# A change to a kernel

A Trainium2 kernel in Tile. Each change is traced through the code before it is run; then its result is given, and at the end why.

## The inputs

From the reference program:

~~~python
D_MODEL = 1024
BATCH = 1
SEQ = 2048
DEPTH = 2
N_A_LAYERS = DEPTH // 2
N_B_LAYERS = DEPTH - N_A_LAYERS
SSM_EXPAND = 2
D_INNER = SSM_EXPAND * D_MODEL
SSM_HEAD_DIM = 64
SSM_HEADS = D_INNER // SSM_HEAD_DIM
SSM_GROUPS = 4
SSM_STATE = 128
CONV_WIDTH = 4
CHUNK = 256
CONV_DIM = D_INNER + 2 * SSM_GROUPS * SSM_STATE
SSM_IN_DIM = D_INNER + CONV_DIM + SSM_HEADS
MLA_HEADS = 16
QK_NOPE = 64
QK_ROPE = 32
V_HEAD = 64
Q_LORA = 384
KV_LORA = 256
ROPE_BASE = 10000.0
Q_BLOCK = 128
MLA_IN_DIM = Q_LORA + MLA_HEADS * V_HEAD
EPS = 1e-6
kernel_name = "yoco_mamba2_mla_hybrid"
~~~

The reference program's inputs, by name, type and shape:

~~~text
x: float32 [1, 2048, 1024]
positions: int32 [1, 2048]
g_pre: float32 [2, 1024]
ssm_w_in: float32 [1, 1024, 5152]
ssm_conv_w: float32 [1, 4, 3072]
ssm_conv_b: float32 [1, 3072]
ssm_dt_bias: float32 [1, 32]
ssm_A_log: float32 [1, 32]
ssm_D: float32 [1, 32]
ssm_g_out: float32 [1, 2048]
ssm_w_out: float32 [1, 2048, 1024]
kv_g_in: float32 [1024]
kv_w_down: float32 [1024, 288]
kv_g_latent: float32 [256]
kv_w_up: float32 [256, 2048]
mla_w_in: float32 [1, 1024, 1408]
mla_g_q: float32 [1, 384]
mla_w_uq: float32 [1, 384, 1536]
mla_w_out: float32 [1, 1024, 1024]
g_final: float32 [1024]
~~~

## The kernel

This version passes the check below. Parts that the changes do not touch are left out, as marked.

~~~python
import heapq
from collections import deque
from contextlib import ExitStack
import numpy as np
import concourse.bass as bass
import concourse.tile as tile
from concourse import mybir
from concourse._compat import with_exitstack
F32 = mybir.dt.float32
F32R = mybir.dt.float32r
BF16 = mybir.dt.bfloat16
F16 = mybir.dt.float16
# ... lines 13 to 18 left out
P = 128
T = 2048
D = 1024
DI = 2048
G = 4
H = 32
NH = 16
EPS = 1e-6
TB = 512
NB = T // TB
KD = D // P
# ... lines 30 to 34 left out
SZ = 4
EV0 = ['big', 'Xp', 'big', 'Sp', 'wsp']
EV1 = ['big', 'yT', 'Xp', 'big', 'Sp']
# ... lines 38 to 44 left out
RANKS = {
# ... lines 46 to 54 left out
    "E": "4820 7032 5941 11903 -484 5049 -1687 -1139 6364 6439 10885 -3760 3896 2631 1947 -2878 "
# ... lines 56 to 79 left out
    "D": "17214 3965 5505 -3742 ",
# ... lines 81 to 96 left out
PACKED = (("ident", P), ("triu", P), ("mask", P), ("g0", KD), ("go", 16), ("cw", 96), ("cb", 24),
          ("g1", KD), ("gk", KD), ("gkl", 2), ("gqs", 3), ("inv", 1),
          ("dtb", H), ("ea", H), ("Dsk", H))
PACK = sum(n for _, n in PACKED)
C1, C2, C3 = 6.28125, 1.93500518798828125e-3, 3.01991598196e-7
class Pace:
# ... lines 103 to 107 left out
        self.slot, self.order, self.coming, self.sums = {}, [], [], []
# ... lines 109 to 133 left out
    def issue(self, e, task, busy, delay=0.0, after=None):
# ... lines 135 to 137 left out
        if after:
            self.at(self.until[e] + delay, after, *task[1:])
# ... lines 140 to 143 left out
    def run(self):
        while True:
# ... lines 146 to 153 left out
            while self.coming and self.coming[0][0] <= self.now:
                _, _, f, args = heapq.heappop(self.coming)
# ... lines 156 to 158 left out
    def fits(self, task):
        kind, n, *at = task
        if kind == "E":
# ... lines 162 to 178 left out
    def tensor(self):
        if self.sums and self.spare["ps"]:
            return self.do_Y(self.sums.pop())
# ... lines 182 to 192 left out
    def do_S(self, n, j, c):
# ... lines 194 to 196 left out
        if j == c == 0:
            self.ready["SP"].append(("D", n))
        self.issue("PE", ("S", n, j, c), 3 * (w / 2.4 + 2.5) + 60 * (c == qb), 200,
                   lambda *t: self.ready["DVE"].append(("M", *t)))
    def do_D(self, n):
        self.issue("SP", ("D", n), (1200, 1200, 1800, 600)[self.jobs[n][1]])
# ... lines 203 to 208 left out
    def do_N(self, n, j):
        qb = self.jobs[n][1]
        self.issue("DVE", ("N", n, j), 250 if qb else 70, 120,
                   lambda n, j: self.ready["ACT"].extend(("E", n, j, c) for c in range(qb + 1)))
    def do_E(self, n, j, c):
        self.take("Pr", n, j, c)
        self.issue("ACT", ("E", n, j, c), 245 + self.width(n, j, c) * 0.832, 175, self.scored_out)
# ... lines 216 to 221 left out
        at = n if n >= 4 * NH - 4 else n // 4 * 4 + 3
# ... lines 223 to 326 left out
class Net:
# ... lines 328 to 331 left out
    def name(self, s):
        self.n += 1
        return f"{s}_{self.n}"
    def t(self, pool, tag, shape, dt=F32, bufs=None):
        return pool.tile(shape, dt, name=self.name(tag), tag=tag, bufs=bufs)
# ... lines 337 to 359 left out
    def split(self, hi, lo, src, scale=None):
        nc = self.nc
        if scale is None:
            nc.scalar.activation(hi, src, AF.Copy)
            nc.vector.tensor_tensor(lo, src, hi.bitcast(F32), ALU.subtract)
        else:
            nc.scalar.activation(hi, src, AF.Copy, scale=scale)
            nc.vector.scalar_tensor_tensor(lo, src, scale, hi.bitcast(F32), ALU.mult, ALU.subtract)
    def pair16(self, hi, lo, src, scale=1.0):
        self.nc.scalar.activation(hi, src, AF.Copy, scale=scale)
        self.nc.vector.scalar_tensor_tensor(lo, src, scale, hi, ALU.mult, ALU.subtract)
    def wunit(self, src, n, scale=None, norm=None):
        with self.tc.high_priority(AHEAD):
# ... lines 373 to 376 left out
            if norm is not None:
                self.nc.scalar.activation(w[1][:, :n], raw[:, :n], AF.Square,
                                          scale=1.0 if scale is None else scale, accum_out=norm)
            self.split(w[0][:, :n], w[1][:, :n], raw[:, :n], scale)
# ... lines 381 to 441 left out
    def dt_norm(self):
        nc, v = self.nc, self.nc.vector
        raw = self.t(self.wp, "wraw", [P, TB], bufs=WRAW)
        self.load_dt(raw)
        q = self.t(self.sp, "cacc", [P, TB], bufs=2)
        v.tensor_tensor(q[:, :KD * H], raw[:, :KD * H], raw[:, :KD * H], ALU.mult)
        v.tensor_reduce(self.nrm[:, :, 3 * G:3 * G + 1], q[:, :KD * H].rearrange("p (k c) -> p k c", k=KD),
                        AX.X, ALU.add)
    def load_dt(self, raw):
        self.nc.sync.dma_start(raw[:, :KD * H].rearrange("p (k c) -> p k c", k=KD),
# ... lines 452 to 495 left out
    def keep2(self, ks):
        nc, v, a = self.nc, self.nc.vector, self.a
        held = []
        for k in ks:
            rows = slice(k * P, (k + 1) * P)
            A, B = (self.t(self.hh, "hx", [P, D], bufs=4) for _ in range(2))
# ... lines 502 to 507 left out
            junk = self.t(self.wp, "wraw", [P, D], BF16, bufs=WRAW)
            for i, (x, g) in enumerate(((A, g1), (B[:, 0:384], g1), (B[:, 384:672], gk))):
                nc.scalar.activation(junk[:, :x.shape[1]], x, AF.Square, scale=g, accum_out=n[:, i:i + 1])
            f = self.row_power(n, 3, self.e2[:, k:k + 1], (g1, gk))
            wide = junk[:, 512:768].rearrange("p (j h i) -> p j h i", j=2, h=8)
            for j in range(2):
                x = junk[:, 256 + 16 * j:272 + 16 * j]
                v.tensor_copy(wide[:, j], x.unsqueeze(1).to_broadcast([P, 8, 16]))
            yield
            self.col_norms(junk[:, 512:768], 2, self.nkr, k == 0)
            for x, g, at in ((B[:, 384:672], 2, KV2), (B[:, 0:384], 1, CQ2),
# ... lines 519 to 523 left out
                if len(held) > 1:
                    nc.sync.dma_start(*held.pop(0))
                yield
        nc.sync.dma_start(*held.pop(0))
# ... lines 528 to 556 left out
    def channel_powers(self):
# ... lines 558 to 567 left out
        v.tensor_copy(row, r.unsqueeze(1).to_broadcast([1, 8, 16]))
# ... lines 569 to 589 left out
    def keep_up(self):
        nc, v, a = self.nc, self.nc.vector, self.a
        held = []
        for k in range(5):
            key = k < 2
            src, r0, gain, n0 = (a["kv_w_up"], k, self.gkl, 0) if key else (a["mla_w_uq"], k - 2, self.gqs, 4)
            rows, g = slice(r0 * P, (r0 + 1) * P), gain[:, r0:r0 + 1]
            A = self.t(self.hh, "hx", [P, D], bufs=4)
            nc.sync.dma_start(A, src[rows, 0:D])
            parts = [A]
            if not key:
                B = self.t(self.hh, "hx", [P, D], bufs=4)
                nc.sync.dma_start(B[:, 0:TB], src[rows, D:D + TB])
# ... lines 603 to 605 left out
            squares = [self.t(self.wp, "wraw", [P, D], BF16, bufs=WRAW)[:, :x.shape[1]] for x in parts]
            for i, x in enumerate(parts):
                nc.scalar.activation(squares[i], x, AF.Square, scale=g, accum_out=n[:, i:i + 1])
# ... lines 609 to 613 left out
            for i in range(2 if key else 3):
# ... lines 615 to 617 left out
                if len(held) > 1:
                    nc.sync.dma_start(*held.pop(0))
                yield
        nc.sync.dma_start(*held.pop(0))
# ... lines 622 to 627 left out
    def beside(parts, more):
        for main in parts:
            for _ in main:
                next(more, None)
                yield
        for _ in more:
            pass
    def w2(self, at, n, k, late=False):
# ... lines 636 to 648 left out
    def dt_pair(self, b):
        nc = self.nc
        w = self.t(self.wp, "wraw", [P, KD, 2, H], F16, bufs=WRAW)
        if b == 1:
            raw = self.t(self.wp, "wraw", [P, TB], bufs=WRAW)
            self.load_dt(raw)
            for k in range(KD):
                self.pair16(w[:, k, 0], w[:, k, 1], raw[:, k * H:(k + 1) * H], self.rw[:, k:k + 1])
# ... lines 657 to 660 left out
    def rsqrt(self, pool, ms, n):
# ... lines 662 to 668 left out
        for _ in range(3):
# ... lines 670 to 677 left out
    def rows_rms(self, tiles, junk, width):
        nc = self.nc
        ms = self.t(self.sm, "ms", [P, 4])
        for i, (x, j) in enumerate(zip(tiles, junk)):
            nc.scalar.activation(j, x, AF.Square, scale=float(width) ** -0.5,
                                 accum_out=ms[:, i:i + 1])
        return self.rsqrt(self.sm, ms[:, :len(tiles)], len(tiles))
    def transposed(self, tiles, k, tag="tr"):
        ps = self.t(self.pp, tag, [P, TB], bufs=4)
        for i, x in enumerate(tiles):
            self.nc.tensor.transpose(ps[:, i * P:(i + 1) * P], x[:, k * P:(k + 1) * P], self.ident)
        return ps
    def constants(self, cp):
        nc, a = self.nc, self.a
        self.pack = cp.tile([P, PACK], F32, name="pack")
        self.idb = cp.tile([P, P], BF16, name="idb")
        self.un2, self.unh2 = cp.tile([P, 1], F32, name="un2"), cp.tile([P, 1], F32, name="unh2")
        self.mk = cp.tile([P, P], BF16, name="mk")
        at = 0
        for name, n in PACKED:
            setattr(self, name, self.pack[:, at:at + n])
            at += n
    def layer_constants(self, cp):
        nc, a = self.nc, self.a
        nc.sync.dma_start(self.pack, a["c_pack"])
        wdt = self.t(self.wp, "wraw", [P, TB], bufs=WRAW)
        nc.sync.dma_start(wdt[:, :KD * H].rearrange("p (k c) -> p k c", k=KD),
                          a["ssm_w_in"][:, DI + 3072:].rearrange("(k p) c -> p k c", p=P))
        self.ones_r = cp.tile([P, P], F32R, name="ones")
        self.ones = self.ones_r.bitcast(F32)
        nc.vector.memset(self.ones, 1.0)
        self.halo = cp.tile([P, 24, 3], F32, name="halo")
        nc.vector.memset(self.halo, 0.0)
        self.halfpi = cp.tile([P, 1], F32, name="halfpi")
        nc.vector.memset(self.halfpi, TWO_PI / 4)
        self.wdt = self.t(self.wp, "wsp", [P, KD, 2, H], F32R, bufs=WSP)
        self.nrm = cp.tile([P, KD, 3 * G + 1], F32, name="nrm")
        self.rw = cp.tile([P, KD], F32, name="rw")
        self.nrmw = cp.tile([P, 32], F32, name="nrmw")
        self.gw = cp.tile([P, 16], F32, name="gw")
        self.unw = cp.tile([P, 1], F32, name="unw")
        self.xg = cp.tile([P, KD], F32, name="xg")
        self.e2 = cp.tile([P, KD], I32, name="e2")
        self.xg2 = cp.tile([P, KD], F32, name="xg2")
        self.e3 = cp.tile([P, 5], I32, name="e3")
        self.xg3 = cp.tile([P, 5], F32, name="xg3")
        self.unk, self.unq = cp.tile([P, 1], F32, name="unk"), cp.tile([P, 1], F32, name="unq")
        self.one16 = cp.tile([P, 1], BF16, name="one16")
        nc.vector.memset(self.one16, 1.0)
        qk = cp.tile([P, 41], F32, name="qk")
        self.nk, self.nq, self.nkr, self.ksc, self.qsc = (
            qk[:, i:i + n] for i, n in ((0, 9), (9, 12), (21, 2), (23, 9), (32, 9)))
        self.gkv = cp.tile([P, 2], F32, name="gkv")
        nc.vector.tensor_scalar(self.gkv, self.gkl, 16.0, None, ALU.mult)
        self.un = cp.tile([P, 1], F32, name="un")
        self.unh = cp.tile([P, 1], F32, name="unh")
        self.split(self.wdt[:, :, 0], self.wdt[:, :, 1], wdt[:, :KD * H].rearrange("p (k c) -> p k c", k=KD))
        nc.vector.tensor_scalar(self.cw, self.cw, 0.5, None, ALU.mult)
        nc.vector.tensor_scalar(self.cb, self.cb, 0.5, None, ALU.mult)
        nc.vector.tensor_scalar(self.gqs, self.gqs, 96.0 ** -0.5, None, ALU.mult)
        nc.scalar.activation(self.ea, self.ea, AF.Exp)
        nc.vector.tensor_copy(self.idb, self.ident)
        nc.vector.tensor_copy(self.mk, self.mask)
    def layers(self):
        with ExitStack() as ctx:
            tc = self.tc
            early = ExitStack()
            self.hh = early.enter_context(tc.tile_pool(name="hh", bufs=8, side="right"))
            self.wp = ctx.enter_context(tc.tile_pool(name="wp", bufs=4))
            self.sp = ctx.enter_context(tc.tile_pool(name="sp", bufs=2))
            cp = ctx.enter_context(tc.tile_pool(name="fc", bufs=1))
            self.fd = ctx.enter_context(tc.tile_pool(name="fd", bufs=2, space=DRAM))
            self.mamba(cp)
            self.mla(early)
# ... lines 752 to 758 stand in the diff
        for part in (self.prep(0, self.g0), self.steps(0), self.xbc(0, 0), self.zgate(0, 0)):
            for _ in part:
                pass
        for n, (b, g) in enumerate(items):
            parts, total = [], 0
            if n:
                parts.append(self.outp(*items[n - 1]))
                total += 8
            if n + 1 < len(items):
                parts += [self.xbc(*items[n + 1]), self.zgate(*items[n + 1])]
                if n > G:
                    parts[0:2] = parts[1::-1]
                elif n == G:
                    parts.insert(2, self.out_power())
                total += 24
            else:
                parts.append(self.mla_gate(0, 0))
                total += 8
            if g == G - 2 and b + 1 < NB:
                self.load_x(b + 1, self.a["x"][(b + 1) * TB:(b + 2) * TB])
                if b == 0:
                    parts = parts[1:] + parts[:1] + [self.row_scale()]
                parts += [self.prep16(b + 1, self.xg), self.steps(b + 1)]
                total += 3
            elif b == 0 and g == 1:
                self.dt_norm()
            elif g == G - 2:
                self.load_x(NB, self.h_d[0:TB])
                parts.append(self.prep16(NB, self.xg2))
                total += 2
            elif g == 0 and b == NB - 1:
                parts = [self.beside(parts, self.value_scale())]
            elif g == 1 and b == NB - 1:
                parts = [self.beside(parts, self.keep_up())]
            elif b == NB - 2:
                parts = [self.beside(parts, self.keep2({0: (0, 1, 2), 1: (3, 4, 5), 3: (6, 7)}[g]))]
            scan, done, step = self.ssd(b, g, items[n + 1] if n + 1 < len(items) else None), 0, 0
            for part in parts:
                for _ in part:
                    step += 1
                    while done * total < 20 * step and done < 20:
                        next(scan, None)
                        done += 1
            for _ in scan:
                pass
        self.tail = self.outp(*items[-1])
    def value_scale(self):
        nc, v = self.nc, self.nc.vector
        raw = [self.t(self.hh, "hx", [P, D], bufs=4) for _ in range(2)]
        mag = [self.t(self.hh, "hx", [P, D], F32R, bufs=4) for _ in range(2)]
        for k in range(2):
            nc.sync.dma_start(raw[k], self.a["kv_w_up"][k * P:(k + 1) * P, 1024:])
        yield
        for k in range(2):
            nc.scalar.activation(mag[k], raw[k], AF.Abs, scale=self.gkl[:, k:k + 1])
            yield
        for n in range(2):
            cs = slice(n * 512, (n + 1) * 512)
            ps = self.t(self.pp, "tr", [P, TB], bufs=4)
            for k in range(2):
                nc.tensor.matmul(ps, self.ones_r, mag[k][:, cs], start=k == 0, stop=k == 1)
            x = self.t(self.wp, "wraw", [P, TB], bufs=WRAW)
            v.tensor_scalar(x, ps, TINY, None, ALU.max)
            yield
            e, f = x.bitcast(I32), self.t(self.wp, "wraw", [P, TB], I32, bufs=WRAW)
            v.tensor_scalar(e, e, 23, None, ALU.logical_shift_right)
            v.tensor_scalar(f, e, -1, 264, ALU.mult, ALU.add)
            yield
            v.tensor_scalar(f, f, 23, None, ALU.logical_shift_left)
            v.tensor_scalar(e, e, -25, None, ALU.add)
            yield
            v.tensor_scalar(e, e, 23, None, ALU.logical_shift_left)
# ... lines 831 to 839 left out
    def load_x(self, b, src, tag="hx"):
        nc = self.nc
        self.xn[b] = xs = [self.t(self.hh, tag, [P, D], bufs=4) for _ in range(4)]
        for i in range(4):
            nc.sync.dma_start(xs[i], src[i * P:(i + 1) * P, :])
        r = self.rows_rms(xs, [self.t(self.sp, "yt", [P, D], BF16, bufs=2) for _ in xs], D)
        parts = 4 if b == 0 else 1
        for c in range(parts):
            for i, x in enumerate(xs):
                v = x[:, c * D // parts:(c + 1) * D // parts]
                if parts > 1 and i == 3:
                    nc.scalar.activation(v, v, AF.Copy, scale=r[:, i:i + 1])
                else:
                    nc.vector.tensor_scalar(v, v, r[:, i:i + 1], None, ALU.mult)
    def prep(self, b, gain):
        xs = self.xn.pop(b)
        self.xT[b] = []
        for k in range(KD):
            ps = self.transposed(xs, k)
            u = self.t(self.xq, "xT", [P, 2, TB], F32R, bufs=8)
            self.split(u[:, 0, :], u[:, 1, :], ps, gain[:, k:k + 1])
            self.xT[b].append(u)
            if k % 4 == 3:
                yield
    def prep16(self, b, factors, tag="tr", each=4):
        xs = self.xn.pop(b)
        self.xT[b] = []
        for k in range(KD):
            ps = self.transposed(xs, k, tag)
            if k % 2 == 0:
                u = self.t(self.xq, "xT", [P, 2, 2, TB], F16, bufs=8)
            w = u[:, k % 2]
            self.pair16(w[:, 0, :], w[:, 1, :], ps, factors[:, k:k + 1])
            self.xT[b].append(w)
            if k % each == each - 1:
                yield
    def xbc(self, b, g):
        nc, w_in, xT = self.nc, self.a["ssm_w_in"], self.xT[b]
        outs = []
        for chans, tag, bufs in (([16 + g, 20 + g], "BC", 4), ([4 * g + j for j in range(4)], "xs", 8)):
            banks = [self.t(self.pp, "mm", [P, TB], bufs=4) for _ in chans]
            def load(k, raw):
                rows = slice(k * P, (k + 1) * P)
# ... lines 883 to 897 left out
                    nc.scalar.activation(w[1], raw[:, :n], AF.Square, accum_out=self.nrm[:, k, at:at + 1])
                    self.split(*w, raw[:, :n])
                return w
            def product(bank, k, i, w, start, stop):
                s = slice(i * P, (i + 1) * P)
                self.mm3(bank, w[0][:, s], w[1][:, s], xT[k][:, 0, :], xT[k][:, 1, :], start, stop)
            def evacuate(bank, i):
                ch = chans[i]
                raw = self.t(self.sp, "craw", [P, TB + 3], bufs=3)
                nc.gpsimd.tensor_copy(raw[:, 0:3], self.halo[:, ch, :])
                nc.scalar.activation(raw[:, 3:], bank, AF.Copy, scale=self.un if b else 1.0)
                nc.gpsimd.tensor_copy(self.halo[:, ch, :], raw[:, TB:TB + 3])
                acc = self.t(self.sp, "cacc", [P, TB], bufs=2)
                wk = [self.cw[:, 4 * ch + k:4 * ch + k + 1] for k in range(4)]
                nc.scalar.activation(acc, raw[:, 0:TB], AF.Identity, scale=wk[0], bias=self.cb[:, ch:ch + 1])
                for k in range(1, 4):
                    nc.vector.scalar_tensor_tensor(acc, raw[:, k:k + TB], wk[k], acc, ALU.mult, ALU.add)
                o = self.t(self.sp, tag, [P, TB], bufs=bufs)
                nc.scalar.activation(o, acc, AF.Tanh)
                nc.vector.scalar_tensor_tensor(o, o, 1.0, acc, ALU.add, ALU.mult)
                outs.append(o)
            yield from self.sweep(KD, banks, weights, product, evacuate)
        self.conv[b, g] = outs
    def zgate(self, b, g):
        nc, xT = self.nc, self.xT[b]
        banks, out = [self.t(self.pp, "mm", [P, TB], bufs=4) for _ in range(4)], []
        def load(k, raw):
            nc.sync.dma_start(raw, self.a["ssm_w_in"][k * P:(k + 1) * P, g * 512:(g + 1) * 512])
        def weights(k):
            if b:
                return self.wpair(b, g, 0, 512, k, load)
            return self.wunit(self.a["ssm_w_in"][k * P:(k + 1) * P, g * 512:(g + 1) * 512], 512,
                              norm=self.nrm[:, k, 3 * g:3 * g + 1])
        def product(bank, k, i, w, start, stop):
            s = slice(i * P, (i + 1) * P)
            self.mm3(bank, xT[k][:, 0, s], xT[k][:, 1, s], *w, start, stop)
        def evacuate(bank, i):
            sz = self.t(self.sp, "sz", [P, TB], bufs=SZ)
            nc.scalar.activation(sz, bank, AF.Tanh, scale=self.unh if b else 0.5)
            nc.vector.scalar_tensor_tensor(sz, sz, 1.0, bank, ALU.add, ALU.mult)
            out.append(sz)
        yield from self.sweep(KD, banks, weights, product, evacuate)
        self.sz[b, g] = out
    def outp(self, b, g):
        nc, a, t0 = self.nc, self.a, b * TB
        if g == 0:
            self.hs[b] = [self.t(self.hh, "hs", [P, D], bufs=4) for _ in range(4)]
            for i in range(4):
                nc.sync.dma_start(self.hs[b][i], a["x"][t0 + i * P:t0 + (i + 1) * P, :])
        hs, yT, rr = self.hs[b], self.yT.pop((b, g)), self.rr.pop((b, g))
        for n in range(2):
            banks = [self.t(self.pp, "mm", [P, TB], bufs=4) for _ in range(4)]
            def weights(j):
                if b:
                    return self.opair(b, g, n, j)
                r0, at = g * 512 + j * P, 4 * g + j
                return self.wunit(a["ssm_w_out"][r0:r0 + P, n * 512:(n + 1) * 512], 512,
                                  self.go[:, at:at + 1], self.nrmw[:, 2 * at + n:2 * at + n + 1])
            def product(bank, j, i, w, start, stop):
                self.mm3(bank, yT[i][:, 0, j, :], yT[i][:, 1, j, :], *w, start, stop)
            def evacuate(bank, i):
                hv = hs[i][:, n * 512:(n + 1) * 512]
                nc.vector.scalar_tensor_tensor(hv, bank, rr[:, i:i + 1], hv, ALU.mult, ALU.add)
            yield from self.sweep(4, banks, weights, product, evacuate)
        if g == G - 1:
            for i in range(4):
                nc.sync.dma_start(self.h_d[t0 + i * P:t0 + (i + 1) * P, :], hs[i])
    def steps(self, b):
        nc, v, xT = self.nc, self.nc.vector, self.xT[b]
        ps = self.t(self.pp, "tr", [P, TB], bufs=4)
        w = self.dt_pair(b) if b else self.wdt
        for k in range(KD):
            for n in range(2):
                nc.tensor.matmul(ps[0:2 * H, :], w[:, k].rearrange("p n h -> p (n h)"), xT[k][:, n, :],
                                 start=k + n == 0, stop=k + n == KD)
        wk = self.t(self.sp, "big", [P, D], bufs=2)
        rt = self.t(self.sp, "yt", [2 * H, TB], bufs=2)
        nc.scalar.activation(rt, ps[0:2 * H, :], AF.Copy, scale=self.un[0:2 * H] if b else 1.0)
        ps = self.t(self.pp, "tr", [P, TB], bufs=4)
        for c in range(4):
            nc.tensor.transpose(ps[:, c * 2 * H:(c + 1) * 2 * H], rt[:, c * P:(c + 1) * P],
                                self.ident[0:2 * H, 0:2 * H])
        both = ps[:, 0:8 * H].rearrange("p (c n h) -> p c n h", c=4, n=2)
        raw, e, q, p, dA, cT = (wk[:, n * P:n * P + P] for n in range(6))
        def tmp(tag):
            return self.t(self.sp, tag, [P, P])
        def b4(x):
            return x.unsqueeze(1).to_broadcast([P, 4, H])
        def v4(x):
            return x.rearrange("p (c h) -> p c h", c=4)
        v.tensor_tensor(v4(raw), both[:, :, 0], b4(self.dtb), ALU.add)
        v.tensor_tensor(v4(raw), both[:, :, 1], v4(raw), ALU.add)
        v.scalar_tensor_tensor(e, raw, -1.0, raw, ALU.mult, ALU.max)
        nc.scalar.activation(e, e, AF.Exp, scale=-1.0)
        v.tensor_scalar(q, e, 2.0, None, ALU.add)
        v.reciprocal(q, q)
        v.tensor_tensor(e, e, q, ALU.mult)
        v.tensor_tensor(q, e, e, ALU.mult)
        v.tensor_scalar(p, q, 2.0 / 17, 2.0 / 15, ALU.mult, ALU.add)
        for n in (13, 11, 9, 7, 5, 3, 1):
            v.tensor_tensor(p, p, q, ALU.mult)
            v.tensor_scalar(p, p, 2.0 / n, None, ALU.add)
        v.tensor_tensor(p, p, e, ALU.mult)
        dt = tmp("d_dt")
        v.scalar_tensor_tensor(dt, raw, 0.0, p, ALU.max, ALU.add)
        v.tensor_tensor(v4(dA), v4(dt), b4(self.ea), ALU.mult)
        ps = self.t(self.pp, "tr", [P, TB], bufs=4)
        nc.tensor.matmul(ps[:, 0:P], self.triu, dA, start=True, stop=True)
        nc.tensor.matmul(ps[:, P:2 * P], self.ones, dA, start=True, stop=True)
        nc.tensor.matmul(ps[:, 2 * P:3 * P], dA, self.triu, start=True, stop=True)
        ncum, ecum, dec, wend = tmp("d_cum"), tmp("d_ecum"), tmp("d_dec"), tmp("d_wend")
        nc.scalar.activation(ncum, ps[:, 0:P], AF.Copy, scale=-1.0)
        nc.scalar.activation(ecum, ncum, AF.Exp)
# ... lines 1011 to 1017 stand in the diff
        self.dtv[b] = dt, ncum, ecum, dec, wend, d
        yield
    def pair(self, tag, n, bufs):
        return self.t(self.sp, tag, [P, 2, n], F32R, bufs=bufs)
    def halves(self, u, x):
# ... lines 1023 to 1036 stand in the diff
        Bt, Ct = self.pair("Bt", P, 2), None
        self.split(Bt[:, 0], Bt[:, 1], pb[:, 0:P])
        if b + c:
            Ct = self.halves(self.pair("Ct", P, 2), CT[:, s])
        CB = self.t(self.sp, "CB", [P, P], bufs=2)
        nc.vector.tensor_tensor(CB, pb[:, P:2 * P], self.triu, ALU.mult)
        nc.gpsimd.tensor_tensor(E, E, ncum[:, h0:h0 + 8].unsqueeze(2).to_broadcast([P, 8, P]), ALU.add)
        nc.gpsimd.tensor_scalar(E, E, 0.0, None, ALU.max)
        act(E, E, AF.Exp, scale=-1.0)
        nc.gpsimd.tensor_tensor(E, E, CB.unsqueeze(1).to_broadcast([P, 8, P]), ALU.mult)
        self.scan[b, g, c] = [E, Bt, Ct]
    def inputs(self, b, g, c):
        nc, v, act = self.nc, self.nc.vector, self.nc.scalar.activation
        dt, ncum, ecum, dec, wend, cumT = self.dtv[b]
        xs = self.conv[b, g][2:]
        s, h0 = slice(c * P, (c + 1) * P), c * H + g * 8
        def v8(x):
            return x.rearrange("p (h d) -> p h d", h=8)
        px = self.t(self.pp, "tr", [P, TB], bufs=4)
        for j in range(4):
            nc.tensor.transpose(px[:, j * P:(j + 1) * P], xs[j][:, s], self.ident)
        Xd, Xw = self.t(self.sp, "Xd", [P, TB], bufs=2), self.t(self.sp, "Xw", [P, TB], bufs=1)
        with self.tc.high_priority(20):
            v.tensor_tensor(v8(Xd), v8(px), dt[:, h0:h0 + 8].unsqueeze(2).to_broadcast([P, 8, 64]), ALU.mult)
# ... lines 1061 to 1069 stand in the diff
        nc, v, act = self.nc, self.nc.vector, self.nc.scalar.activation
        dt, ncum, ecum, dec, wend, cumT = self.dtv[b]
        ms, e2 = self.t(self.sm, "ms", [P, 4]), self.t(self.sm, "e2y", [P, 4], I32)
        self.yT[b, g] = []
# ... lines 1074 to 1079 stand in the diff
        if b:
            old = self.halves(self.pair("Sp", TB, 1), self.state[g])
        for c in range(4):
            h0 = c * H + g * 8
            later = (b, g, c + 1) if c < 3 else after and (*after, 0)
            def heads(x):
                return x[:, h0:h0 + 8].unsqueeze(2).to_broadcast([P, 8, 64])
            first = b == 0 and c == 0
            last = b == NB - 1 and c == 3
            if later:
                self.decays(*later)
            yield
            E, Bt, Ct, Xd, y, Xp = self.scan.pop((b, g, c))
            yi = self.t(self.pp, "tr", [P, TB], bufs=4)
            for h in range(8):
                hc = slice(h * 64, (h + 1) * 64)
# ... lines 1096 to 1108 stand in the diff
                if first:
                    st = self.state[g] = self.t(self.sp, f"st{g}", [P, TB], bufs=1)
                    v.tensor_copy(st, pst)
                else:
                    st = self.state[g]
                    nc.gpsimd.tensor_tensor(v8(st), v8(st), heads(dec), ALU.mult)
                    v.tensor_tensor(st, st, pst, ALU.add)
                if c < 3:
                    old = self.halves(self.pair("Sp", TB, 1), st)
            yield
            if later:
                self.inputs(*later)
            yield
            if b:
                v.scalar_tensor_tensor(y, y, self.un, szs[c], ALU.mult, ALU.mult)
            else:
                v.tensor_tensor(y, y, szs[c], ALU.mult)
            u = self.t(self.sp, "yt", [P, 2, TB], F16, bufs=2) if b else None
            junk = u[:, 1].bitcast(BF16) if b else self.t(self.sp, "yt", [P, TB], bufs=2)
            act(junk, y, AF.Square, scale=0.5 * 512.0 ** -0.5, accum_out=ms[:, c:c + 1])
            if b:
                v.tensor_scalar(e2[:, c:c + 1], ms[:, c:c + 1].bitcast(I32), 24, None, ALU.logical_shift_right)
                s = self.t(self.sm, "ys", [P, 1], I32)
                v.tensor_scalar(s, e2[:, c:c + 1], -1, 198, ALU.mult, ALU.add)
                v.tensor_scalar(s, s, 23, None, ALU.logical_shift_left)
                self.pair16(u[:, 0], u[:, 1], y, s.bitcast(F32))
                if c % 2 == 0:
                    two = self.t(self.sp, "yT", [P, 2, 8, P], F16, bufs=4)
                nc.sync.dma_start(two[:, c % 2], u.rearrange("p s c -> p (s c)"), transpose=True)
                self.yT[b, g].append(two[:, c % 2].rearrange("p (s j) t -> p s j t", s=2))
                yield
                continue
            ps = self.t(self.pp, "tr", [P, TB], bufs=4)
            for j in range(4):
                nc.tensor.transpose(ps[:, j * P:(j + 1) * P], y[:, j * P:(j + 1) * P], self.ident)
            u = self.t(self.sp, "yT", [P, 2, 4, P], F32R, bufs=4)
            self.split(u[:, 0], u[:, 1], ps.rearrange("p (j t) -> p j t", j=4))
            self.yT[b, g].append(u)
            yield
        r = self.rsqrt(self.sm, ms, 4)
        rr = self.t(self.sm, "rr", [P, 4])
        if b:
            v.tensor_scalar(e2, e2, 56, None, ALU.add)
            v.tensor_scalar(e2, e2, 23, None, ALU.logical_shift_left)
            v.scalar_tensor_tensor(rr, r, self.unw, e2.bitcast(F32), ALU.mult, ALU.mult)
        else:
            v.tensor_scalar(rr, r, 0.5, None, ALU.mult)
        self.rr[b, g] = rr
        del self.conv[b, g]
    def ev(self, dt=F16):
        self.evs = self.evs[1:] + self.evs[:1]
        tag = self.evs[0]
        if tag == "wsp":
            return self.t(self.wp, tag, [P, 2, TB], dt, bufs=WSP)
        bufs = {"big": 2, "yT": 4}.get(tag, 1)
        return self.t(self.sp, tag, [P, 2, TB], dt, bufs=bufs)
    def mla(self, early):
        def go(part, n=99):
            for _ in range(n):
                if next(part, self) is self:
                    break
        for b in range(NB):
            last = b == NB - 1
            if not last:
                self.load_x(NB + b + 1, self.h_d[(b + 1) * TB:(b + 2) * TB], "hs" if b == 1 else "hx")
            tables = self.rope_tables(b)
            self.evs = EV0 if b == 0 else EV1
            kv = self.mla_kv_down(b, tables)
            go(kv, 1)
            cq = self.mla_cq(b)
            go(cq, 1)
            go(kv)
# ... lines 1181 to 1192 left out
            after = iter(()) if last else self.prep16(NB + b + 1, self.xg2, "mm", 1)
            for n in range(8):
                go(main, 1)
                go(up, 1)
                if not last:
                    go(after, 1)
# ... lines 1199 to 1202 left out
            go(after)
            self.xT.pop(NB + b)
# ... lines 1205 to 1207 left out
    def rope_tables(self, b):
        nc, v = self.nc, self.nc.vector
        pi = self.t(self.sp, "yt", [P, TB], I32, bufs=2)
        nc.sync.dma_start(pi, self.a["positions"][b * TB:(b + 1) * TB].partition_broadcast(P))
        ang = self.t(self.sp, "sz", [P, TB], bufs=4)
# ... lines 1213 to 1220 left out
        cos = self.t(self.sp, "sz", [P, TB], bufs=4)
        v.scalar_tensor_tensor(cos, ang, -1.0, ang, ALU.mult, ALU.max)
        nc.scalar.activation(cos, cos, AF.Sin, scale=-1.0, bias=self.halfpi)
        nc.scalar.activation(ang, ang, AF.Sin)
        return cos, ang
    def rope(self, p1, p2, cos, sin, d1, d2, n, t0, scale):
        nc, v = self.nc, self.nc.vector
        for pa, fa, pb, fb, op, d in ((p1, cos, p2, sin, ALU.subtract, d1), (p1, sin, p2, cos, ALU.add, d2)):
            x = self.t(self.sp, "cacc", [P, TB], bufs=2)
            y = self.t(self.sp, "craw", [P, TB], bufs=3)
# ... lines 1231 to 1234 left out
            self.pair16(u[:n, 0, :], u[:n, 1, :], x[:n], scale[:n])
            nc.gpsimd.dma_start(d[:, :, t0:t0 + TB], u[:n])
    def token_gemm(self, xT, w, width, tag):
        banks = [self.t(self.pp, tag, [P, TB], bufs=4) for _ in range(4)]
        for k in range(KD):
            u = w(k)
            for i in range(4):
                s = slice(i * P, (i + 1) * P)
                self.mm3(banks[i][:, :width], xT[k][:, 0, s], xT[k][:, 1, s],
                         u[0][:, :width], u[1][:, :width], k == 0, k == KD - 1)
        return banks
    def latent(self, banks, width, total):
        nc = self.nc
        raw = [self.t(self.sp, "xs", [P, TB], bufs=8) for _ in range(4)]
        for i in range(4):
            nc.scalar.activation(raw[i][:, :total], banks[i][:, :total], AF.Copy, scale=self.un2)
        nrm = [x[:, :width] for x in raw]
        r = self.rows_rms(nrm, [self.t(self.sp, "yt", [P, D], BF16, bufs=2)[:, :width] for _ in raw], width)
# ... lines 1253 to 1255 left out
    def turned(self, nrm, factors, place):
        out = [[] for _ in factors]
# ... lines 1258 to 1264 left out
    def mla_kv_down(self, b, tables):
        nc = self.nc
        banks = self.token_gemm(self.xT[NB + b], lambda k: self.w2(KV2, 288, k), 288, "mm")
        nrm, raw = self.latent(banks, 256, 288)
        yield
        self.cT, self.cV = self.turned(nrm, (self.xg3[:, 0:2], 2048.0),
# ... lines 1271 to 1279 left out
    def mla_cq(self, b):
        banks = self.token_gemm(self.xT[NB + b], lambda k: self.w2(CQ2, 384, k), 384, "tr")
        nrm, _ = self.latent(banks, 384, 384)
        yield
        self.qT += self.turned(nrm, (self.xg3[:, 2:5],),
                               lambda: self.t(self.sp, "yT", [P, 2, TB], F16, bufs=4))[0]
    def mla_gate(self, b, n):
        nc, v, xT, t0 = self.nc, self.nc.vector, self.xT[NB + b], b * TB
        banks = [self.t(self.pp, "mm" if n == 0 else "tr", [P, TB], bufs=4) for _ in range(4)]
        def weights(k):
            return self.w2(GA2 + n * 1024, 512, k, b + n > 0)
        def product(bank, k, i, w, start, stop):
            s = slice(i * P, (i + 1) * P)
            self.mm3(bank, w[0][:, s], w[1][:, s], xT[k][:, 0, :], xT[k][:, 1, :], start, stop)
        def evacuate(bank, i):
            sz = self.t(self.sp, "xs", [P, TB], bufs=8)
            nc.scalar.activation(sz, bank, AF.Tanh, scale=self.unh2)
            v.scalar_tensor_tensor(sz, sz, 1.0, bank, ALU.add, ALU.mult)
            r0 = n * 512 + i * P
            (nc.sync if b == NB - 1 else nc.gpsimd).dma_start(self.gate_d[r0:r0 + P, t0:t0 + TB], sz)
        yield from self.sweep(KD, banks, weights, product, evacuate)
    def mla_up(self, b, tables):
        nc, cT, cV, t0 = self.nc, self.cT, self.cV, b * TB
        def bank(tag):
            return self.t(self.pp, tag, [P, TB], bufs=4)
        def chan(xT, u, i, tag):
            ps, s = bank(tag), slice(i * P, (i + 1) * P)
            for k, x in enumerate(xT):
                self.mm3(ps, u[k][:, 0, s], u[k][:, 1, s], x[:, 0], x[:, 1], k == 0, k == len(xT) - 1)
            return ps
        def out(ps, d, scale):
            u = self.ev()
            self.pair16(u[:, 0, :], u[:, 1, :], ps, scale)
# ... lines 1313 to 1326 left out
        while ahead:
            (n, w), ahead = ahead, next(todo, None)
            qT = self.qT
            for i in range(2 if n == 6 else 4):
                at = n % 2 * 4 + i
                r0 = at * P
                if n < 2:
                    out(chan(cT, w, i, "tr"), self.kn_d[r0:r0 + P], self.ksc[:, at:at + 1])
                elif n < 4:
                    ps, s = bank("tr"), slice(i * P, (i + 1) * P)
# ... lines 1337 to 1342 left out
                    h0 = 8 * (n - 2)
                    nc.gpsimd.dma_start(self.v_d[h0:h0 + 8, :, 4 * b + i].rearrange("h p d -> p h d"),
# ... lines 1345 to 1351 left out
    def open_heads(self):
# ... lines 1353 to 1355 left out
        self.K = [self.t(self.hp, "K", [P, 4, T], F16, bufs=2) for _ in range(2)]
# ... lines 1357 to 1366 left out
    def load_k(self, h, lo, hi, q=None):
        q, ts = q or self.nc.gpsimd, slice(lo * TB, hi * TB)
        K = self.keys[h] = self.K[h % 2][0:96, 0:2]
        q.dma_start(K[0:64, :, ts], self.kn_d[h * 64:(h + 1) * 64, :, ts])
    def load_kr(self, lo, hi):
        ts = slice(lo * TB, hi * TB)
        for K in self.K:
            self.nc.gpsimd.dma_start(K[64:96, 0:2, ts], self.kr_d[:, :, :, ts].rearrange("r q s t -> (r q) s t"))
    def held(self, i):
        while len(self.X) <= i:
            self.X.append(self.t(self.xq, "xT", [P, 4, TB], F16, bufs=8))
# ... lines 1378 to 1382 left out
    def load_q(self, h, n, q=None):
        q, ts = q or self.nc.gpsimd, slice(n * TB, (n + 2) * TB)
# ... lines 1385 to 1389 left out
    def place_lows(self, sp, n):
# ... lines 1391 to 1393 left out
        return out + [self.t(sp, "PL", [P, TB], F16, bufs=n - 12) for _ in range(n - 12)]
    def load_wo(self, k):
        raw = self.t(self.wo, "wr", [P, 2, TB], bufs=4)
        self.nc.sync.dma_start(raw.rearrange("p n c -> p (n c)"), self.a["mla_w_out"][k * P:(k + 1) * P, :])
        self.wraw.append(raw)
    def split_wo(self, k):
# ... lines 1400 to 1405 left out
        self.nc.scalar.activation(hi, self.wraw[k], AF.Copy)
# ... lines 1407 to 1409 left out
    def load_gated(self, b, k, o, gt, rb):
        ts, rows = slice(b * TB, (b + 1) * TB), slice(k * P, (k + 1) * P)
        self.nc.sync.dma_start(o, self.o_d[rows, ts])
        self.nc.sync.dma_start(gt, self.gate_d[rows, ts])
        for j in range(2):
            self.nc.sync.dma_start(rb[j * 64:(j + 1) * 64], self.ri_d[2 * k + j, ts].partition_broadcast(64))
# ... lines 1416 to 1419 left out
    def attention(self):
        with ExitStack() as ctx:
# ... lines 1422 to 1426 left out
            sp = ctx.enter_context(self.tc.tile_pool(name="asp", bufs=2, reuse_waits="tile"))
            with self.tc.manual_schedule():
                self.heads(sp)
    def heads(self, sp):
# ... lines 1431 to 1434 left out
        jobs, slot = pace.jobs, pace.slot
        sums, outs, left = {}, {}, {}
        psum = [self.t(self.pp, tag, [P, TB], bufs=4) for tag in ("mm", "tr") for _ in range(4)]
        made = {name: [self.t(sp, name, shape, dt, bufs=BUFS[name]) for _ in range(BUFS[name])] for name, shape, dt in (
            ("Pr", [P, TB], F32), ("HL", [P, 2, TB], F16), ("PX", [P, 8, TB], F16), ("PH", [P, TB], F16))}
        made["PL"] = self.place_lows(sp, BUFS["PL"])
        ring = [self.t(sp, "mx", [P, 6], bufs=8) for _ in range(8)]
        for m in ring:
            v.memset(m[:, 5:6], PSHIFT)
        moves = [self.t(sp, "nm", [P, 1], bufs=8) for _ in range(8)]
# ... lines 1445 to 1448 left out
        def S(n, j, c):
# ... lines 1450 to 1456 left out
            qs, ks = slice(j * P, (j + 1) * P), slice(c * TB, c * TB + w)
# ... lines 1458 to 1463 left out
        def D(n):
# ... lines 1465 to 1486 left out
        def E(n, j, c):
# ... lines 1488 to 1502 left out
        def A(n, k):
            c = slice(pace.first(n, k) * P, TB)
            nc.scalar.activation(tile("PH", n, k)[:, c], bank("T", n, k)[:, c], AF.Copy)
        def B(n, k):
            c = slice(pace.first(n, k) * P, TB)
# ... lines 1508 to 1524 left out
        def V(n, k):
            both = not pace.paired(n, k)
            w = vals[jobs[n][0]][:, k, :]
            product(n, k, slice(0, P), w, 0)
            if both:
                product(n, k, slice(0, P), w, 1)
        def W(n, g):
            for i, k in enumerate(LOWS[jobs[n][1]][g]):
                half_rows = slice(64 * (i % 2), 64 * (i % 2) + 64)
                product(n, k, half_rows, vals[jobs[n][0]][:, k, 0:64], 1)
        def F(n):
            u = outs[n] = self.t(sp, "Os", [64, TB], bufs=2)
            nc.scalar.activation(u, bank("O", n)[64:128, :], AF.Copy)
        def C(n):
            v.tensor_tensor(outs[n], bank("O", n)[0:64, :], outs[n], ALU.add)
        def R(n):
            h, qb = jobs[n]
            rows = slice(4 * qb if h == NH - 1 else 0, 4 * qb + 4)
# ... lines 1543 to 1548 left out
        def Z(n):
# ... lines 1550 to 1552 left out
            nc.scalar.activation(r, bank("Y", n)[:m, 0:P], AF.Copy, scale=0.5 * PSCALE)
            end = (4 * qb + 4) * P
            nc.sync.dma_start(self.ri_d[h, end - m * P:end].rearrange("(j q) -> j q", q=P), r)
        def O(n):
            h, qb = jobs[n]
            nc.sync.dma_start(self.o_d[h * 64:(h + 1) * 64, qb * TB:(qb + 1) * TB], outs.pop(n))
        steps = dict(S=S, M=M, N=N, E=E, D=D, C=C, L=L, X=X, T=T, A=A, B=B, V=V, W=W, F=F, O=O, R=R, Y=Y, Z=Z)
        end = max(i for i, task in enumerate(pace.order) if task[0] == "X")
        for i, (what, *where) in enumerate(pace.order):
            steps[what](*where)
            if i == end:
                for k in range(4):
                    self.split_wo(k)
                    if k < 2:
                        parts = early(k)
                        self.gate(k, *parts)
                        u = self.t(self.xq, "xT", [P, 2, TB], F32R, bufs=8)
                        self.split(u[:, 0], u[:, 1], parts[0])
                        self.oT.append((u[:, 0], u[:, 1]))
    def back(self):
        nc, a, v = self.nc, self.a, self.nc.vector
        with ExitStack() as ctx:
            sp = ctx.enter_context(self.tc.tile_pool(name="bsp", bufs=2, reuse_waits="tile"))
# ... lines 1576 to 1587 left out
            def products(ps, u, k, i, n):
                s = slice(i * P, (i + 1) * P)
# ... lines 1590 to 1593 left out
            def final(b, tiles, at):
                r = self.rows_rms(tiles, [self.t(sp, "junk", [P, D], BF16, bufs=2) for _ in tiles], D)
# ... lines 1596 to 1599 left out
            def rows(b):
                hs = [self.t(sp, "h", [P, D], bufs=5) for _ in range(4)]
                for i in range(4):
                    r0 = b * TB + i * P
                    nc.sync.dma_start(hs[i], self.h_d[r0:r0 + P, :])
                return hs
            banks = {(n, i): bank(n) for n in range(2) for i in range(4)}
            for k in range(KD):
# ... lines 1608 to 1613 left out
                if k == 2:
                    gf = sp.tile([P, D], F32, name="gf")
                    nc.sync.dma_start(gf, a["g_final"].partition_broadcast(P))
            hs = rows(0)
            for b in range(1, NB):
                oT = []
                for n in range(2):
                    for i in range(4):
                        residual(hs[i], banks[n, i], n)
# ... lines 1623 to 1625 left out
                final(b - 1, hs, 0)
                oT += [gated(b, k) for k in range(6, KD)]
                hs = rows(b)
# ... lines 1629 to 1635 left out
            for i, h in enumerate(hs):
                ms = self.t(sp, "ms", [P, 2], bufs=2)
                for n in range(2):
# ... lines 1639 to 1642 left out
                    nc.scalar.activation(self.t(sp, "junk", [P, D], BF16, bufs=2)[:, :512], hv, AF.Square,
                                         scale=float(D) ** -0.5, accum_out=ms[:, n:n + 1])
# ... lines 1645 to 1649 left out
                nc.scalar.activation(lo, lo, AF.Copy, scale=r)
# ... lines 1651 to 1653 left out
    def run(self):
        tc = self.tc
        with ExitStack() as whole:
            cp = whole.enter_context(tc.tile_pool(name="const", bufs=1))
            dp = whole.enter_context(tc.tile_pool(name="dram", bufs=1, space=DRAM))
            self.pp = whole.enter_context(tc.tile_pool(name="pp", bufs=4, space=PSUM))
            self.sm = whole.enter_context(tc.tile_pool(name="sm", bufs=4))
            self.constants(cp)
            self.h_d = dp.tile([T, D], F32, name="h_d")
            self.gate_d = dp.tile([D, T], F32, name="gate_d")
            self.o_d = dp.tile([D, T], F32, name="o_d")
# ... lines 1665 to 1671 left out
            self.wdt_d = dp.tile([P, KD * 2 * H], F16, name="wdt_d")
            self.wo_d = dp.tile([DI, 2, 2, TB], F16, name="wo_d")
            self.w16_d = dp.tile([D, G, 2560], F16, name="w16_d")
            self.w2_d = dp.tile([D, ALL2], F16, name="w2_d")
# ... lines 1676 to 1681 left out
def layout(x, positions, g_pre, ssm_w_in, ssm_conv_w, ssm_conv_b, ssm_dt_bias, ssm_A_log, ssm_D,
# ... lines 1683 to 1700 left out
    out = {
        "x": np.asarray(x)[0], "positions": np.asarray(positions)[0],
        "c_pack": np.concatenate([pack[k] for k, _ in PACKED], axis=1),
# ... lines 1704 to 1712 left out
def kernel(**inputs):
# ... lines 1714 to 1720 left out
    aps["out"] = nc.dram_tensor("out_0_dram", (T, D), F32, kind="ExternalOutput").ap()
# ... lines 1722 to 1724 left out
    return r.results[0]["out_0_dram"].reshape(1, T, D)
~~~

## The check

Each version is built for the chip and then run in the instruction-level simulator with its race detector on. The run must end, and the outputs must be finite and agree with the reference within bounds. A version can fail by a data race, a semaphore race, a deadlock, NaN or inf, wrong values, a read of memory that it has not written, or a refusal by the build. The simulator fills memory that was never written with NaN and refuses most reads of bytes that still belong to an earlier tile. Tile gives a tile its slot at its first write; tiles of one tag take their slots in the order in which the code first writes them, while other ready work may be reordered; a deadlock over slots is found when the kernel is built.

## Change 1, to the kernel above

~~~diff
--- before.py
+++ after.py
@@ -752,7 +752,7 @@
     def mamba(self, cp):
         nc = self.nc
         self.state = [None] * G
-        self.xn, self.xT, self.dtv, self.conv, self.sz, self.yT, self.rr, self.hs, self.scan = {}, {}, {}, {}, {}, {}, {}, {}, {}
+        self.xn, self.xT, self.dtv, self.conv, self.sz, self.yT, self.rr, self.hs, self.scan, self.fetched = ({} for _ in range(10))
         items = [(b, g) for b in range(NB) for g in range(G)]
         self.load_x(0, self.a["x"][0:TB])
         self.layer_constants(cp)
@@ -1011,7 +1011,6 @@
         nc.scalar.activation(dec, ps[:, P:2 * P], AF.Exp, scale=-1.0)
         v.tensor_tensor(wend, ps[:, P:2 * P], ncum, ALU.add)
         nc.scalar.activation(wend, wend, AF.Exp, scale=-1.0)
-        v.tensor_tensor(wend, wend, dt, ALU.mult)
         v.tensor_copy(cT, ps[:, 2 * P:3 * P])
         d = self.fd.tile([P, P], F32, name=self.name("cumT"), tag="cumT")
         nc.sync.dma_start(d, cT)
@@ -1023,14 +1022,17 @@
         self.nc.scalar.activation(u[:, 0], x, AF.Copy)
         self.nc.gpsimd.tensor_tensor(u[:, 1], x, u[:, 0].bitcast(F32), ALU.subtract)
         return u
+    def fetch(self, b, g, c):
+        E = self.fetched[b, g, c] = self.t(self.sp, "big", [P, D], bufs=2).rearrange("p (h t) -> p h t", h=8)
+        h0, cumT = c * H + g * 8, self.dtv[b][5]
+        self.nc.sync.dma_start(E.rearrange("p h t -> p (h t)"),
+                               cumT[h0:h0 + 8, :].rearrange("h t -> (h t)").partition_broadcast(P))
     def decays(self, b, g, c):
         nc, act = self.nc, self.nc.scalar.activation
         dt, ncum, ecum, dec, wend, cumT = self.dtv[b]
         BT, CT = self.conv[b, g][0:2]
         s, h0 = slice(c * P, (c + 1) * P), c * H + g * 8
-        E = self.t(self.sp, "big", [P, D], bufs=2).rearrange("p (h t) -> p h t", h=8)
-        nc.sync.dma_start(E.rearrange("p h t -> p (h t)"),
-                          cumT[h0:h0 + 8, :].rearrange("h t -> (h t)").partition_broadcast(P))
+        E = self.fetched.pop((b, g, c))
         pb = self.t(self.pp, "tr", [P, TB], bufs=4)
         nc.tensor.transpose(pb[:, 0:P], BT[:, s], self.ident)
         nc.tensor.matmul(pb[:, P:2 * P], BT[:, s], CT[:, s], start=True, stop=True)
@@ -1061,9 +1063,7 @@
         y = self.t(self.sp, "y", [P, TB], bufs=2)
         skip = self.Dsk[:, g * 8:g * 8 + 8].unsqueeze(2).to_broadcast([P, 8, 64])
         v.tensor_tensor(v8(y), v8(px), skip, ALU.mult)
-        for h in range(8):
-            hc = slice(h * 64, (h + 1) * 64)
-            act(Xw[:, hc], px[:, hc], AF.Copy, scale=wend[:, h0 + h:h0 + h + 1])
+        nc.gpsimd.tensor_tensor(v8(Xw), v8(Xd), wend[:, h0:h0 + 8].unsqueeze(2).to_broadcast([P, 8, 64]), ALU.mult)
         Xp = self.halves(self.pair("Xp", TB, 1), Xw)
         self.scan[b, g, c] += [Xd, y, Xp]
     def ssd(self, b, g, after):
@@ -1074,6 +1074,8 @@
         def v8(x):
             return x.rearrange("p (h d) -> p h d", h=8)
         if b + g == 0:
+            self.fetch(0, 0, 0)
+            self.fetch(0, 0, 1)
             self.decays(0, 0, 0)
             self.inputs(0, 0, 0)
         szs = self.sz.pop((b, g))
@@ -1096,13 +1098,15 @@
                 for t in (slice(0, 64), slice(64, P)):
                     nc.tensor.matmul(yi[t, hc], E[:, h, t], Xd[:, hc], start=True, stop=True)
             v.tensor_tensor(y, y, yi, ALU.add)
+            if c < 2 or after:
+                self.fetch(*((b, g, c + 2) if c < 2 else (*after, c - 2)))
             yield
             if not first:
                 pi = self.t(self.pp, "tr", [P, TB], bufs=4)
                 self.late3(pi, Ct[:, 0], Ct[:, 1], old[:, 0], old[:, 1])
                 t = self.t(self.sp, "yt", [P, TB], bufs=2)
                 v.tensor_tensor(v8(t), v8(pi), heads(ecum), ALU.mult)
-                nc.gpsimd.tensor_tensor(y, y, t, ALU.add)
+                v.tensor_tensor(y, y, t, ALU.add)
             if not last:
                 pst = self.t(self.pp, "tr", [P, TB], bufs=4)
                 self.late3(pst, Bt[:, 0], Bt[:, 1], Xp[:, 0], Xp[:, 1])
~~~

### Trace

1. The diff, hunk by hunk.
- `mamba`: adds the dict `self.fetched`; ten names, `range(10)`.
- `steps`: drops `wend *= dt`; touches tag "d_wend".
- New `fetch`: allocates a "big" tile (pool `sp`, `bufs=2`, [128, 1024] fp32) and issues the broadcast DMA of rows `h0:h0+8` of `self.dtv[b][5]` on the sync queue.
- `decays`: takes `E` from `self.fetched.pop` in place of the allocation and DMA.
- `inputs`: eight ScalarE copies from PSUM `px` become one GpSimd `tensor_tensor` of `Xd` and `wend` into `Xw`.
- `ssd` start: `fetch(0,0,0)` and `fetch(0,0,1)` before `decays(0,0,0)`.
- `ssd` loop: after `y += yi`, a fetch two chunks ahead.
- `y += t` moves from GpSimd to VectorE.

2. Arithmetic of `Xw`. Old: `px * (exp(-(tot + ncum)) * dt)`. New: `Xd * exp(-(tot + ncum))`, where `Xd = px * dt[:, h0:h0+8]`, written just above by `v.tensor_tensor(v8(Xd), v8(px), dt...)`. The same `h0` indexes both factors, so the product is equal up to one fp32 rounding. `wend` has no other reader in the printed lines.

3. Legality of the moved operations. The Trainium skill, "PSUM — Partial Sum Buffer", states that GpSimd cannot touch PSUM. `Xw`, `Xd` and `wend` all come from pool `sp`, which is SBUF; `px` is no longer read for `Xw`. The shapes are [128, 8, 64] on all three operands, all starting at partition 0. The VectorE add takes `y` and `t`, both SBUF [128, 512] from partition 0. The next GpSimd instruction is the subtraction in `halves`, which reads `Xw` and also `u[:, 0]`; ScalarE writes `u[:, 0]` from `Xw`, so that dependency places the subtraction after the `Xw` write. The removed ScalarE reads of `px` only shorten the life of that "tr" tile; Tile regenerates the waits from the data flow.

4. Keys of `self.fetched`. Item (0,0): fetched (0,0,0) and (0,0,1); `decays(0,0,0)` pops the first. c=0: `decays(0,0,1)` pops, then fetch (0,0,2). c=1: pop 2, fetch 3. c=2: pop 3, fetch `(*after, 0)`. c=3: `later = (*after, 0)` pops it, then fetch `(*after, 1)`. The next item at c=0 pops (b,g,1). Last item (3,3): `after` is None, fetches happen at c=0 and 1 only, and pops end at c=2. Every pop has its fetch.

5. "big" slots inside a block. At the fetch of E(c+2), E(c) has had its last reader traced (the matmuls on `E[:, h, t]`), and E(c+1) is live. Two slots suffice: E(c+2) takes the slot of E(c). But between fetches both slots now stay occupied, where before only one was held from the matmuls of E(c) to the next `decays`. The other user of the tag is `wk = self.t(self.sp, "big", [P, D], bufs=2)` in `steps`, so the position of `steps(b+1)` matters.

6. Does `self.dtv[b+1]` exist when fetched? `fetch(b+1, 0, 0)` is traced at c=2 of item (b, 3). `steps(b+1)` is among the parts of item (b, 2) (`g == G - 2`), whose loop runs every part to its end, and `self.dtv[b] = ...` precedes its `yield`. The entry exists one item earlier. "cumT" is a DRAM tile (pool `fd`): that of block b+1 is written while block b's is read, and block b-1's last fetch is long traced.

7. Where does `steps(b+1)` fall in the scan of (b, 2)? The scan has five yields per chunk: after `decays`, after the fetch, after the state update, after `inputs`, and at the end, 20 in all. total = 8 + 24 + 3 = 35. By the totals, `outp` gives 8 yields, `xbc` and `zgate` 24, `prep16` 2 (k = 3, 7), and `steps` 1. `sweep` and `row_scale` are left out, so these counts rest on the constants. Before the body of `steps` runs, step = 34; the loop runs while `done * 35 < 680`, so done reaches 20 (19·35 = 665 < 680). Twenty calls of `next` reach the last yield of c=3. The body of `steps(b+1)` is therefore traced after all of chunk 3. An extra yield from `row_scale` does not change this.

8. State of "big" at that point, with (b, 2) = (0, 2). At c=2, fetch (0,3,0) took the slot of E(0,2,2). At c=3, `decays(0,3,0)` worked on it, the matmuls read E(0,2,3), and fetch (0,3,1) took the slot of E(0,2,3). Live tiles: E(0,3,0) and E(0,3,1). Their last readers, the matmuls in `ssd(0,3)` at c=0 and c=1, are traced later. `wk` is then first written by `v.tensor_tensor(v4(raw), both[:, :, 0], ...)` and needs a third slot. In the old code only E(0,3,0) was live here, so `wk` took the free slot.

9. Is that a cycle, or only a delay? Tag order of first writes: E(0,3,0), E(0,3,1), `wk`, E(0,3,2), E(0,3,3), E(1,0,0). `wk` waits for the release of E(0,3,0), meaning its matmuls into `yi` at c=0 of (0,3). Those need E(0,3,0), `Xd` from `inputs(0,3,0)` (traced at c=3 of (0,2), reading `dtv[0]`), and a new "tr" tile `yi`. No data of `steps(1)` is needed, and other ready work may be reordered. The tags remain to be tested.

10. The "tr" order. `steps` writes three "tr" tiles: ps1 (dt matmuls), ps2 (transposes, read as `both`), and ps3, written by `nc.tensor.matmul(ps[:, 0:P], self.triu, dA, ...)`. `dA` is a slice of `wk`: `raw, e, q, p, dA, cT = (wk[:, n * P:n * P + P] ...)`. So the first write of ps3 needs `wk`. The following "tr" tiles in code order are `pb` of `decays(0,3,1)` and then `yi` of (0,3,0). Tiles of one tag are first written in code order, so `yi` cannot be written before ps3.

11. The chain: `wk` waits for a "big" slot; the slot of E(0,3,0) frees only after the matmuls into `yi`; `yi` comes after ps3; ps3 needs `dA` in `wk`. The other slot, E(0,3,1), frees only after a still later `yi`, also behind ps3. The four "tr" slots do not help, because the block is the order, not the count. The cycle is closed.

12. Does `steps(0)` meet the same trouble? It runs before any fetch, so `wk` is released first. After the last item, no fetch is pending, so `ev()` finds "big" as before. No new tag or larger tile appears, so space is unchanged.

13. Weighing. The arithmetic, the operands and the dictionary keys close. The one fault is the slot cycle at `steps(1)` in item (0,2), repeated at (1,2) and (2,2). Its position rests on the yield totals, yet any position after the first fetch of the item leaves two E tiles live, except inside the same segment as the matmuls, where no yield lies. It holds on every schedule and should be reported as a deadlock over slots when the kernel is built.

Verdict before the run: it deadlocks (chance of passing: 7 in 100).

### Result

The version deadlocked.

~~~text
DeadlockException: Deadlock detected!
Tile hs_1188_6151 (needed by I-6155, InstDMACopy from kernel.py::946) is waiting for a slot of tag 'hs' of pool 'hh' (bufs=4); all of that tag's slots are held by hs_307_1639, hs_308_1640, hs_309_1641, hs_310_1642.
Tile Ct_832_4240 (needed by I-4241, InstActivation from kernel.py::1022) is waiting for a slot of tag 'Ct' of pool 'sp' (bufs=2); all of that tag's slots are held by Ct_754_3823, Ct_792_4042.
Tile big_719_3710 (needed by I-3718, InstTensorTensor from kernel.py::988) is waiting for a slot of tag 'big' of pool 'sp' (bufs=2); all of that tag's slots are held by big_630_3223, big_679_3488.
Tile hx_1649_8604 (needed by I-8606, InstDMACopy from kernel.py::502) is waiting for a slot of tag 'hx' of pool 'hh' (bufs=4); all of that tag's slots are held by hx_1279_6639, hx_1280_6640, hx_1281_6641, hx_1282_6642.
Tile craw_1035_5362 (needed by I-5363, InstTensorCopy from kernel.py::907) is waiting for a slot of tag 'craw' of pool 'sp' (bufs=3); all of that tag's slots are held by craw_1032_5344, craw_993_5117, craw_998_5145.
Tile sz_899_4656 (needed by I-4657, InstActivation from kernel.py::936) is waiting for a slot of tag 'sz' of pool 'sp' (bufs=4); all of that tag's slots are held by sz_643_3295, sz_644_3304, sz_650_3327, sz_651_3336.
Tile wsp_958_4915 (needed by I-4916, InstActivation from kernel.py::378) is waiting for a slot of tag 'wsp' of pool 'wp' (bufs=6); all of that tag's slots are held by wsp_924_4729, wsp_926_4738, wsp_937_4805, wsp_939_4814, wsp_949_4865, wsp_951_4874.
Tile wraw_968_4975 (needed by I-4976, InstDMACopy from kernel.py::887) is waiting for a slot of tag 'wraw' of pool 'wp' (bufs=3); all of that tag's slots are held by wraw_957_4913, wraw_959_4922, wraw_967_4971.
If the tiles on a line above must be live at the same time, raise bufs= for their tag or give some of them another tag.
  line 1726, in kernel: with tile.TileContext(nc) as tc:
~~~

## Trying a fix

Steps 7 to 11 found this: big_719_3710 is `wk`, needed at line 988, and big_630_3223 and big_679_3488 are E(0,3,0) and E(0,3,1). The waiting Ct_832_4240 is downstream. Fetching E(0,3,1) after `steps(1)` keeps two slots sufficient, at no extra space.

~~~diff
--- before.py
+++ after.py
@@ -1079,4 +1079,6 @@
             self.decays(0, 0, 0)
             self.inputs(0, 0, 0)
+        elif g == G - 1 and b + 1 < NB:
+            self.fetch(b, g, 1)
         szs = self.sz.pop((b, g))
         if b:
@@ -1099,5 +1101,5 @@
                     nc.tensor.matmul(yi[t, hc], E[:, h, t], Xd[:, hc], start=True, stop=True)
             v.tensor_tensor(y, y, yi, ALU.add)
-            if c < 2 or after:
+            if c < 2 or after and not (c == 3 and g == G - 2 and b + 1 < NB):
                 self.fetch(*((b, g, c + 2) if c < 2 else (*after, c - 2)))
             yield
~~~

The tag order becomes E(b,3,0), `wk`, E(b,3,1): `wk` takes the slot of E(b,2,3), whose matmuls are traced before `steps(b+1)`. E(b,3,1) follows `wk` and is stored before `decays(b,3,1)` pops it, as in the passing kernel's order. Every key keeps one fetch and no tile is added. The remaining risk is another fault that the build's refusal hid, in the moved GpSimd and VectorE work or the other early fetches; none shows in the printed lines. Chance of passing: 88 in 100.

The patched version passed the check.

The pass confirms that the "big" order at `steps(b+1)` was the fault and that no second one lay behind it for the check; the patched version was not run on a chip. The patch cures the fault. It gives up the two-chunk lead of E(b,3,1) in blocks 0 to 2, now fetched in the same scan segment as its `decays`. The `Xw` and `y` hunks passed with the rest, and no run tested them alone.

## Why change 1 failed

The rule is the check's own: tiles of one tag are first written in code order. It puts `yi` behind the "tr" tile that needs `dA`, so the `E` slots cannot free before `wk` is written. The message does not name this edge; it comes from the code. Before the change `decays` allocated `E`, which left one "big" slot free when `steps` was traced.

The build yields no kernel.

On a chip. The build stops while the instructions are being ordered, so no program exists and nothing reaches a chip.

The trace in hindsight. Steps 8 to 11 decided it. Step 5 is inexact where it calls `wk` the other user of "big": `ev()` takes that tag too, as step 12 notes, but only after the scan. Step 2 is inexact on the rounding: each form rounds two products, and the inner ones differ, so the results can differ by more than one fp32 rounding; the verdict did not turn on it. Step 7 recounts: total 8 + 24 + 3 = 35, five yields in each of four chunks, 665 < 680. It rested on the left-out `sweep` and `row_scale`. The list of following "tr" tiles in step 10 rests on left-out lines too, but a further "tr" tile there would still leave `yi` behind ps3. The message shows `wk` waiting on two earlier "big" tiles and does not say which chunks they belong to; that they are E(0,3,0) and E(0,3,1) comes from the count, and the pass of a patch that moves only the fetch of E(b,3,1) bears it out. The patched version keeps `fetch` and the `Xw` and `y` edits, and its pass supports steps 2 to 4 in the simulator only. The repeats at (1,2) and (2,2), named in step 13, were not seen as deadlocks of their own; the patch covers them too.

To carry over. When a prefetch is moved earlier so that its tiles fill every slot of a tag, list the other allocations of that tag and test whether the holders' last readers come, by data or by the write order of another tag, after something that needs the new tile.
